# A change to a kernel

A Trainium2 kernel in Tile for eight cores. Each change is traced through the code before it is run; then its result is given, and at the end why.

## The inputs

From the reference program:

~~~python
D_MODEL = 1024
BATCH = 1
SEQ = 512
DEPTH = 1
CHUNK = 64
D_RNN = 1024
RNN_BLOCKS = 16
RNN_BLOCK_DIM = D_RNN // RNN_BLOCKS
CONV_WIDTH = 4
LRU_C = 8.0
N_HEADS = 16
N_KV_HEADS = 4
HEAD_DIM = 64
D_ATTN = N_HEADS * HEAD_DIM
D_KV = N_KV_HEADS * HEAD_DIM
IDX_HEADS = 8
IDX_DIM = 64
TOPK_MAX = 256
D_FF = 4 * D_MODEL
N_BRANCHES = 2
EPS = 1e-6
SPLITS = (D_RNN, D_RNN, D_ATTN, D_KV, D_KV, IDX_HEADS * IDX_DIM, IDX_DIM, IDX_HEADS, N_BRANCHES * D_MODEL)
D_IN = D_RNN + D_RNN + D_ATTN + D_KV + D_KV + IDX_HEADS * IDX_DIM + IDX_DIM + IDX_HEADS + N_BRANCHES * D_MODEL
kernel_name = "hybrid_rglru_dsa_block"
_drawn_inputs = setup_float32
def setup_float32(seed: int = 0) -> dict:
    key = jax.random.key(0)
    ks = jax.random.split(key, 24)
    f32 = jnp.float32
    def nrm(k, shape, scale):
        return jax.random.normal(k, shape, f32) * scale
    a0 = jax.random.uniform(ks[9], (DEPTH, D_RNN), f32, 0.9, 0.999) ** (1.0 / LRU_C)
    rg_lambda = jnp.log(a0) - jnp.log1p(-a0)
    return {
        "x": nrm(ks[0], (BATCH, SEQ, D_MODEL), 1.0),
        "norm1_w": 1.0 + nrm(ks[1], (DEPTH, D_MODEL), 0.02),
        "w_in": nrm(ks[2], (DEPTH, D_MODEL, D_IN), D_MODEL ** -0.5),
        "conv_w": nrm(ks[3], (DEPTH, CONV_WIDTH, D_RNN), CONV_WIDTH ** -0.5),
        "conv_b": nrm(ks[4], (DEPTH, D_RNN), 0.02),
        "rg_wa": nrm(ks[5], (DEPTH, RNN_BLOCKS, RNN_BLOCK_DIM, RNN_BLOCK_DIM), RNN_BLOCK_DIM ** -0.5),
        "rg_ba": nrm(ks[6], (DEPTH, D_RNN), 0.02),
        "rg_wx": nrm(ks[7], (DEPTH, RNN_BLOCKS, RNN_BLOCK_DIM, RNN_BLOCK_DIM), RNN_BLOCK_DIM ** -0.5),
        "rg_bx": nrm(ks[8], (DEPTH, D_RNN), 0.02),
        "rg_lambda": rg_lambda,
        "q_norm_w": 1.0 + nrm(ks[10], (DEPTH, HEAD_DIM), 0.02),
        "k_norm_w": 1.0 + nrm(ks[11], (DEPTH, HEAD_DIM), 0.02),
        "idx_k_norm_w": 1.0 + nrm(ks[12], (DEPTH, IDX_DIM), 0.02),
        "w_o_rnn": nrm(ks[13], (DEPTH, D_RNN, D_MODEL), D_RNN ** -0.5),
        "w_o_attn": nrm(ks[14], (DEPTH, D_ATTN, D_MODEL), D_ATTN ** -0.5),
        "gate_b": nrm(ks[15], (DEPTH, N_BRANCHES, D_MODEL), 0.02),
        "w_out": nrm(ks[16], (DEPTH, D_MODEL, D_MODEL), D_MODEL ** -0.5),
        "norm2_w": 1.0 + nrm(ks[17], (DEPTH, D_MODEL), 0.02),
        "w_ff_in": nrm(ks[18], (DEPTH, D_MODEL, D_FF), D_MODEL ** -0.5),
        "w_ff_out": nrm(ks[19], (DEPTH, D_FF, D_MODEL), D_FF ** -0.5),
    }
def setup_float32(seed=0):
    import zlib
    import numpy as np
    out = dict(_drawn_inputs(seed))
    spreads = {}
    factors = {'norm1_w': 4.131,
     'rg_ba': 8.0,
     'rg_bx': 8.0,
     'q_norm_w': 8.0,
     'k_norm_w': 8.0,
     'idx_k_norm_w': 7.249,
     'gate_b': 8.0,
     'norm2_w': 9.116}
    for name, (base, spread) in spreads.items():
        noise = np.random.default_rng([zlib.crc32(name.encode()), seed]).standard_normal(out[name].shape)
        drawn = base * np.exp(spread * noise) if base else spread * noise
        out[name] = __import__('jax').numpy.asarray(drawn.astype(out[name].dtype))
    for name, factor in factors.items():
        out[name] = (out[name] * factor).astype(out[name].dtype)
    return out
def setup_inputs():
    return {k: jnp.asarray(v).astype(jnp.bfloat16) for k, v in setup_float32(0).items()}
~~~

## The kernel

This version passes the check below. Parts that the changes do not touch are left out, as marked.

~~~python
import ml_dtypes
import numpy as np
import concourse.bass as bass
from concourse import mybir
from concourse.kernels.custom_comms.mesh import (
    tile_mesh_allgather_device, tile_mesh_alltoall_device, tile_mesh_einops_device)
BF = mybir.dt.bfloat16
F32 = mybir.dt.float32
ACT = mybir.ActivationFunctionType
ALU = mybir.AluOpType
AX = mybir.AxisListType
CORES = ("core_a", "core_b", "hbm")
GROUPS = [list(range(8))]
EPS = 1e-6
def input_shard_spec():
    return {
        "x": (None, CORES, None),
        "conv_w": (None, None, CORES),
        "conv_b": (None, CORES),
        "rg_wa": (None, CORES, None, None),
        "rg_ba": (None, CORES),
        "rg_wx": (None, CORES, None, None),
# ... lines 23 to 27 left out
    }
def _constants():
    ident = np.eye(128, dtype=np.float32)
    misc = np.kron(np.eye(16), np.full((4, 4), 1.0 / 1024)).astype(np.float32)
    sel = np.zeros((128, 4, 64), np.float32)
    for rt in range(128):
        for f in range(4):
            sel[rt, f, (rt % 16) * 4 + f] = 1.0
    key = np.arange(512)
    vis = np.zeros((8, 512), np.float32)
    for c in range(8):
        vis[c] = np.where(key < 64 * (c + 1), -key * 1e-20, -1e30)
    return ident.astype(ml_dtypes.bfloat16), misc, vis, sel.reshape(128, 256).astype(ml_dtypes.bfloat16)
def kernel(tc, ins, outs):
# ... lines 42 to 45 left out
    d_misc = nc.inline_tensor(misc_np, name="c_misc")
    d_sel = nc.inline_tensor(sel_np, name="c_sel")
    d_vis = nc.inline_tensor(vis_np, name="c_vis")
    w_in = ins["w_in"][0]
    def gather(dst, src, pattern, stream):
        tile_mesh_allgather_device(tc, dst, src, pattern, replica_groups=GROUPS, stream=stream)
    with (
# ... lines 53 to 58 left out
    ):
        def P(shape, dt=F32, tag="a", bufs=None):
            return psp.tile(shape, dt, name="ps_" + tag, tag=tag, bufs=bufs or {"a": 5, "t": 2, "acc": 1}[tag])
        def ins_of(i):
            return i.ins if hasattr(i, "ins") else i
        def after(i, on, why):
            tc.add_manual_dep(ins_of(i), ins_of(on).name,
                              mybir.DependencyInfo(mybir.DependencyClass.Sync, mybir.DependencyReason.DATA), reason=why)
        def kp(src):
            return src.rearrange("(k p) c -> p k c", p=128)
        xo = act.tile([64, 1024], BF, name="xo", tag="xo")
        nc.sync.dma_start(out=xo[:], in_=ins["x"][0])
        vecA = cst.tile([16, 128], BF, name="vecA")
        nc.vector.memset(vecA[:], 0.0)
        nc.scalar.dma_start(out=vecA[0:8, :], in_=ins["norm1_w"][0].rearrange("(a b) -> a b", b=128))
        identb = cst.tile([128, 128], BF, name="identb")
# ... lines 75 to 77 left out
        w_ik = wts.tile([128, 8, 72], BF, name="w_ik")
        nc.sync.dma_start(out=w_ik[:], in_=kp(w_in[:, 4096:4168]))
        lamc = cst.tile([128, 1], BF, name="lamc")
        nc.scalar.dma_start(out=lamc[:], in_=ins["rg_lambda"][:].rearrange("o (p c) -> p (o c)", c=1))
        w_iq = [wts.tile([128, 8, 256], BF, name=f"w_iq{h}", tag=f"w_iq{h}") for h in range(2)]
        for hf in range(2):
            nc.sync.dma_start(out=w_iq[hf][:], in_=kp(w_in[:, 3584 + hf * 256:3840 + hf * 256]))
        w_kv = wts.tile([128, 8, 512], BF, name="w_kv", tag="s8a")
        nc.sync.dma_start(out=w_kv[:], in_=kp(w_in[:, 3072:3584]))
        vecB = cst.tile([32, 128], BF, name="vecB")
# ... lines 88 to 94 left out
        for r0, nm in ((18, "k_norm_w"), (19, "q_norm_w")):
# ... lines 96 to 99 left out
        vis = cst.tile([128, 256], F32, name="vis")
        for hf in range(2):
# ... lines 102 to 104 left out
        for nm in ("rg_wa", "rg_wx"):
            t = wts.tile([128, 128], BF, name="bd_" + nm)
# ... lines 107 to 110 left out
        ones = cst.tile([128, 1], F32, name="ones")
        nc.vector.memset(ones[:], 1.0)
        nhalf = cst.tile([128, 8], F32, name="nhalf")
        nc.vector.memset(nhalf[:], -0.5)
        zer = cst.tile([1, 640], BF, name="zer")
        nc.vector.memset(zer[:], 0.0)
        blk = cst.tile([128, 2], F32, name="blk")
# ... lines 118 to 120 left out
        lst = act.tile([128, 129], F32, name="lst")
        nc.vector.memset(lst[:, 0:1], 3.0e38)
        identf = cst.tile([128, 128], F32, name="identf")
        nc.vector.tensor_copy(identf[:], identb[:])
        foldm = cst.tile([128, 64], F32, name="foldm")
        nc.vector.tensor_tensor(foldm[:], identf[:, 0:64], identf[:, 64:128], ALU.add)
        wps = P([128, 512], tag="acc")
        def warm(n):
            for _ in range(n):
                nc.tensor.matmul(wps[:, 0:128], lhsT=identb[:], rhs=identb[:], start=True, stop=True)
        xps = P([128, 8, 64], BF, tag="t")
# ... lines 132 to 136 left out
        vt = cst.tile([128, 16], F32, name="vt")
        nc.vector.tensor_copy(vt[:], vps[:])
        nw1, iw_n = vt[:, 0:8], vt[:, 8:9]
        o32 = act.tile([128, 8, 64], F32, name="o32", tag="o32")
        oh = act.tile([128, 8, 64], BF, name="oh")
        ol = act.tile([128, 8, 64], BF, name="ol")
        nc.vector.tensor_tensor(o32[:], xps[:], nw1.unsqueeze(2).to_broadcast([128, 8, 64]), ALU.mult)
        nc.vector.tensor_copy(oh[:], o32[:])
        w_ikd = wts.tile([128, 8, 128], BF, name="w_ikd")
        for hf in range(2):
            nc.vector.tensor_copy(w_ikd[:, :, hf * 64:(hf + 1) * 64], w_ik[:, :, 0:64])
        nc.vector.tensor_tensor(ol[:], o32[:], oh[:], ALU.subtract)
        junk = wrk.tile([128, 1024], BF, name="junk", tag="raw")
        sso = act.tile([64, 1], F32, name="sso")
        nc.scalar.activation(junk[0:64, :], xo[:], ACT.Square, accum_out=sso[:])
        st2 = act.tile([64, 2], F32, name="st2")
        nc.vector.tensor_scalar(st2[:, 0:1], sso[:], 1.0 / 1024, EPS, ALU.mult, ALU.add)
        ep2 = act.tile([128, 1], F32, name="ep2")
# ... lines 155 to 160 left out
        sqk = act.tile([64, 64], F32, name="sqk")
        nc.scalar.activation(sqk[:], ikps[0:64, :], ACT.Square)
        ikw = act.tile([128, 64], F32, name="ikw")
        nc.vector.tensor_scalar(ikw[:], ikps[:], iw_n, None, ALU.mult)
        sps = P([64, 1])
        nc.tensor.matmul(sps[:], lhsT=sqk[:], rhs=blk[0:64, 0:1], start=True, stop=True)
        nc.vector.tensor_tensor(st2[:, 1:2], sps[:], ep2[0:64, :], ALU.add)
        rs2 = act.tile([64, 2], F32, name="rs2")
        nc.gpsimd.tensor_tensor(rs2[:], st2[:], nhalf[0:64, 0:2], ALU.pow)
        sp1 = act.tile([128, 4], F32, name="sp1")
        nc.scalar.activation(sp1[:, 0:1], lamc[:], ACT.Abs)
        nc.scalar.activation(sp1[:, 1:2], sp1[:, 0:1], ACT.Exp, scale=-1.0)
        nc.scalar.activation(sp1[:, 2:3], sp1[:, 1:2], ACT.Ln, bias=1.0)
        nc.scalar.activation(sp1[:, 1:2], sp1[:, 0:1], ACT.Exp, scale=-1.0)
        xoT = act.tile([128, 8, 64], BF, name="xoT")
        nc.scalar.copy(xoT[:], xps[:])
        iqps = [P([128, 2, 64], tag="t"), P([128, 2, 64])]
        def iq_cols(c):
            for n, (k, r) in enumerate([(k, r) for k in range(8) for r in (oh, ol)]):
                nc.tensor.matmul(iqps[c // 2][:, c % 2, :], lhsT=w_iq[c // 2][:, k, c % 2 * 128:c % 2 * 128 + 128],
                                 rhs=r[:, k, :], start=(n == 0), stop=(n == 15))
# ... lines 182 to 187 left out
        ik32 = act.tile([128, 64], F32, name="ik32")
        nc.vector.tensor_tensor(ik32[:], ikw[:], rob[1][:], ALU.mult)
        iko = act.tile([128, 2, 64], BF, name="iko")
        nc.vector.tensor_copy(iko[:, 0, :], ik32[:])
        e0last = nc.vector.tensor_tensor(iko[:, 1, :], ik32[:], iko[:, 0, :], ALU.subtract)
        ika = act.tile([128, 2, 512], BF, name="ika")
        gather(ika[:], iko[:], "R p a c -> S p a (R c)", "e0")
        robs = act.tile([128, 64], F32, name="robs")
        nc.scalar.copy(robs[:], rob[0][:])
        ho = act.tile([128, 8, 64], BF, name="ho")
        nc.vector.tensor_tensor(ho[:], o32[:], robs[:].unsqueeze(1).to_broadcast([128, 8, 64]), ALU.mult)
        hT = act.tile([128, 8, 512], BF, name="hT", tag="hT")
        gather(hT[:], ho[:], "R p k c -> S p k (R c)", "e0b")
        chain = []
        def wload(t, src, on=None):
            d = nc.sync.dma_start(out=t, in_=src)
            if len(chain) >= 3:
                after(d, chain[-3], "few loads in flight")
            if on is not None:
                after(d, on, "load order")
            chain.append(d)
        def wcol(name, off, n, on=None):
            t = wts.tile([128, 8, n], BF, name=name)
            wload(t[:], kp(w_in[:, bass.ds(pid * n + off, n)]), on)
            return t
        def wrows(name, src, kt, n, pieces, on=None, tag=None):
            t = wts.tile([128, kt, n], BF, name=name, tag=tag or name)
            z = kt // pieces
            for i in range(pieces):
                wload(t[:, i * z:(i + 1) * z, :], kp(src)[:, i * z:(i + 1) * z, :], on)
            return t
        w_rx = wcol("w_rx", 0, 128, e0last)
        w_q = [wrows(f"w_q{h}", w_in[:, 2048 + h * 512:2560 + h * 512], 8, 512, 2, e0last) for h in range(2)]
        w_rg = wcol("w_rg", 1024, 128)
        w_g = wcol("w_g", 4168, 256)
        w_oa = wrows("w_oa", ins["w_o_attn"][0], 8, 1024, 4)
        w_or = wrows("w_or", ins["w_o_rnn"][0], 8, 1024, 4)
        w_out = wrows("w_out", ins["w_out"][0], 8, 1024, 4)
        blk4 = cst.tile([64, 64], F32, name="blk4")
        wload(blk4[:], d_misc[:])
        sel = cst.tile([128, 4, 64], BF, name="sel")
        wload(sel[:].rearrange("p a b -> p (a b)"), d_sel[:])
        for c in range(1, 4):
            iq_cols(c)
        iqh = act.tile([128, 4, 64], BF, name="iqh")
        iql = act.tile([128, 4, 64], BF, name="iql")
        for h in range(2):
            hsl = slice(2 * h, 2 * h + 2)
            nc.scalar.copy(iqh[:, hsl, :], iqps[h][:])
            nc.vector.tensor_tensor(iql[:, hsl, :], iqps[h][:], iqh[:, hsl, :], ALU.subtract)
        accs = act.tile([128, 512], F32, name="accs", tag="accs")
        for j in range(4):
# ... lines 240 to 244 left out
            if j == 0:
                iwps = P([64, 8], tag="t")
                for n, (k, r) in enumerate([(k, r) for k in range(8) for r in (oh, ol)]):
                    nc.tensor.matmul(iwps[:], lhsT=r[:, k, :], rhs=w_ik[:, k, 64:72], start=(n == 0), stop=(n == 15))
                iw2 = act.tile([128, 4], F32, name="iw2")
                iwr = iwps[:].rearrange("p (j t) -> p j t", t=2)
                nc.vector.tensor_copy(iw2[0:64, :], iwr[:, :, 0])
                nc.vector.tensor_copy(iw2[64:128, :], iwr[:, :, 1])
                nc.vector.tensor_scalar(sp1[:, 3:4], lamc[:], -1.0, 0.0, ALU.mult, ALU.max)
                sp4 = act.tile([128, 2], F32, name="sp4")
                nc.vector.tensor_scalar(sp4[:, 0:1], sp1[:, 2:3], sp1[:, 3:4], 4.0, ALU.add, ALU.mult)
                nc.vector.tensor_scalar(sp4[:, 1:2], sp4[:, 0:1], -1.0, None, ALU.mult)
            if j == 1:
                vps2 = P([128, 32], BF, tag="t")
                nc.tensor.transpose(vps2[:], vecB[:], identb[0:32, 0:32])
                vtB = cst.tile([128, 32], F32, name="vtB")
                nc.scalar.copy(vtB[:], vps2[:])
                cw = vtB[:, 8:12]
                dg = cst.tile([128, 4, 128], BF, name="dg")
# ... lines 264 to 269 left out
            else:
                rl = wrk.tile([128, 512], F32, name="rl", tag="raw")
                nc.scalar.activation(rl[:], sp[:], ACT.Relu)
                nc.vector.scalar_tensor_tensor(accs[:], rl[:], iw2[:, j:j + 1], accs[:], ALU.mult, ALU.add)
        kvps = P([128, 2, 64], tag="t")
        for c in range(2):
            for n, (k, r) in enumerate([(k, r) for k in range(8) for r in (oh, ol)]):
                nc.tensor.matmul(kvps[:, c, :], lhsT=w_kv[:, k, c * 128:(c + 1) * 128], rhs=r[:, k, :],
                                 start=(n == 0), stop=(n == 15))
        cps = P([128, 256])
        for hf in range(2):
            nc.tensor.matmul(cps[hf * 64:(hf + 1) * 64, :], lhsT=foldm[:], rhs=accs[:, hf * 256:(hf + 1) * 256],
                             start=True, stop=True)
        sc = act.tile([128, 256], F32, name="sc")
        nc.vector.tensor_tensor(sc[:], cps[:], vis[:], ALU.add)
        wk = act.tile([128, 256], F32, name="wk")
        def rounds(lo, hi):
            for r in range(lo, hi):
                cur = sc if r == 0 else wk
                m8 = lst[:, 1 + 8 * r:9 + 8 * r]
                nc.vector.max(m8, cur[:])
                if r < 15:
                    nc.vector.match_replace(wk[:], m8, cur[:], -3.0e38)
        rounds(0, 11)
        nw2, cb, kw = vtB[:, 0:8], vtB[:, 12:13], vtB[:, 18:19]
        hb = cst.tile([128, 5], F32, name="hb")
        nc.gpsimd.tensor_scalar(hb[:], vtB[:, 13:18], 0.5, None, ALU.mult)
        qw = cst.tile([128, 1], F32, name="qw")
        nc.gpsimd.tensor_scalar(qw[:], vtB[:, 19:20], -0.125, None, ALU.mult)
        def sums(raw, nch, dup, nm):
            sq = act.tile([128, nch, 64], F32, name="sq" + nm, tag="n0" + nm)
            nc.scalar.activation(sq[:], raw[:], ACT.Square)
            n2 = 1 if dup else 2
            s_ps = P([128, nch // 2, n2], tag="t")
            for j in range(nch // 2):
                if dup:
                    nc.tensor.matmul(s_ps[:, j, :], lhsT=sq[0:64, 2 * j:2 * j + 2, :].rearrange("p a b -> p (a b)"),
                                     rhs=blk[0:64, 0:1], start=True, stop=True)
                else:
                    nc.tensor.matmul(s_ps[:, j, :], lhsT=sq[:, 2 * j:2 * j + 2, :].rearrange("p a b -> p (a b)"),
                                     rhs=blk[:], start=True, stop=True)
            f = act.tile([128, nch // 2 * n2], F32, name="f" + nm)
            nc.scalar.activation(f[:], s_ps[:].rearrange("p a b -> p (a b)"), ACT.Identity, bias=ep2[:, 0:1])
            fr = act.tile([128, nch // 2, n2], F32, name="fr" + nm)
            nc.gpsimd.tensor_tensor(fr[:].rearrange("p a b -> p (a b)"), f[:], nhalf[:, 0:nch // 2 * n2], ALU.pow)
            return fr
        def bcast(fr, nch, dup):
            b_ps = P([128, nch, 64])
            for j in range(nch // 2):
                dst = b_ps[:, 2 * j:2 * j + 2, :].rearrange("p a b -> p (a b)")
                if dup:
                    nc.tensor.matmul(dst, lhsT=fr[:, j, 0:1].to_broadcast([128, 128]), rhs=identf[:], start=True, stop=True)
                else:
                    for gl in range(2):
                        nc.tensor.matmul(dst[gl * 64:(gl + 1) * 64, :], lhsT=fr[:, j, gl:gl + 1].to_broadcast([128, 64]),
                                         rhs=identf[:], start=True, stop=True)
            return b_ps
        def qbcast(fr):
            return bcast(fr, 8, False)
        def apply(raw, fr, nch, dup, wvec, hi, lo, nm):
            b_ps = bcast(fr, nch, dup)
            bs = act.tile([128, nch, 64], F32, name="bs" + nm, tag="n0" + nm)
            nc.scalar.activation(bs[:], b_ps[:], ACT.Copy, scale=wvec)
            n32 = act.tile([128, nch, 64], F32, name="n32" + nm)
            nc.gpsimd.tensor_tensor(n32[:], raw[:], bs[:], ALU.mult)
            nc.scalar.copy(hi, n32[:])
            return nc.gpsimd.tensor_tensor(lo, n32[:], hi, ALU.subtract)
        def proj(w, c=0):
            ps = P([128, 512])
            for k in range(8):
                nc.tensor.matmul(ps[:], lhsT=w[:, k, c * 128:(c + 1) * 128], rhs=hT[:, k, :], start=(k == 0), stop=(k == 7))
            return ps
        kraw = act.tile([128, 2, 2, 64], F32, name="kraw")
        for d in range(2):
            for e in range(2):
                nc.scalar.copy(kraw[d * 64:(d + 1) * 64, :, e, :], kvps[e * 64:(e + 1) * 64, :, :])
        rps = proj(w_rx)
        kr4 = kraw[:].rearrange("p a b c -> p (a b) c")
        qraw = act.tile([128, 8, 64], F32, name="qraw", tag="qraw")
        def q_half(hf):
            qps = P([128, 4, 64])
            for j in range(4):
                for n, (k, r) in enumerate([(k, r) for k in range(8) for r in (oh, ol)]):
                    nc.tensor.matmul(qps[:, j, :], lhsT=w_q[hf][:, k, j * 128:(j + 1) * 128],
                                     rhs=r[:, k, :], start=(n == 0), stop=(n == 15))
            return qps
        rx = act.tile([128, 515], BF, name="rx")
        nc.gpsimd.memset(rx[:, 0:3], 0.0)
        nc.scalar.copy(rx[:, 3:515], rps[:])
        qp0 = q_half(0)
        nc.scalar.copy(qraw[:, 0:4, :], qp0[:])
        frk = sums(kr4, 4, True, "k")
        vvps = P([128, 2, 64], tag="t")
        for c in range(2):
            for k in range(8):
                nc.tensor.matmul(vvps[:, c, :], lhsT=w_kv[:, k, 256 + c * 128:384 + c * 128], rhs=ho[:, k, :],
                                 start=(k == 0), stop=(k == 7))
        xcp = P([128, 512])
        for j in range(4):
            nc.tensor.matmul(xcp[:], lhsT=dg[:, j, :], rhs=rx[:, j:j + 512], start=(j == 0), stop=(j == 3))
        xcb = act.tile([128, 512], BF, name="xcb")
        nc.scalar.activation(xcb[:], xcp[:], ACT.Identity, bias=cb)
        vo = act.tile([128, 2, 64], BF, name="vo")
        nc.scalar.copy(vo[:], vvps[:])
        vT = act.tile([128, 2, 512], BF, name="vT")
        gather(vT[:], vo[:], "R p a c -> S p a (R c)", "e1v")
        qp1 = q_half(1)
        kvs = act.tile([128, 2, 4, 64], BF, name="kvs")
        apply(kr4, frk, 4, True, kw, kvs[:, 0], kvs[:, 1], "k")
        kva = act.tile([128, 8, 512], BF, name="kva")
        gather(kva[:], kvs[:].rearrange("p a b c -> p (a b) c"), "R p a c -> S p a (R c)", "e1k")
        nc.scalar.copy(qraw[:, 4:8, :], qp1[:])
        frq = sums(qraw, 8, False, "q")
        ths = []
        for b in range(2):
            ps = P([128, 512])
            nc.tensor.matmul(ps[:], lhsT=bd[b][:], rhs=xcb[:], start=True, stop=True)
            th = act.tile([128, 512], F32, name=f"th{b}", tag=f"th{b}")
            nc.scalar.activation(th[:], ps[:], ACT.Tanh, bias=hb[:, b:b + 1], scale=0.5)
            ths.append(th)
        ga = act.tile([128, 512], F32, name="ga", tag="ga")
        nc.scalar.activation(ga[:], ths[0][:], ACT.Exp, scale=sp4[:, 1:2], bias=sp4[:, 1:2])
        gt = act.tile([128, 512], F32, name="gt", tag="gt")
        nc.scalar.activation(gt[:], ths[0][:], ACT.Tanh, scale=sp4[:, 0:1], bias=sp4[:, 0:1])
        g1 = act.tile([128, 512], F32, name="g1", tag="g1")
        nc.scalar.activation(g1[:], ga[:], ACT.Square)
        ix = act.tile([128, 512], F32, name="ix")
        nc.vector.scalar_tensor_tensor(ix[:], ths[1][:], 1.0, xcb[:], ALU.add, ALU.mult)
        rounds(11, 13)
        nc.vector.scalar_tensor_tensor(g1[:], g1[:], 1.0, gt[:], ALU.add, ALU.mult)
        rounds(13, 16)
        a2a = act.tile([128, 8, 3, 64], BF, name="a2a")
        gps = proj(w_rg)
        qh = act.tile([128, 8, 64], BF, name="qh")
        ql = act.tile([128, 8, 64], BF, name="ql")
        sq_ps = qbcast(frq)
        gate = act.tile([128, 512], F32, name="gate")
        nc.scalar.copy(gate[:], gps[:])
        x2 = act.tile([128, 512], F32, name="x2")
        nc.scalar.activation(x2[:], gps[:], ACT.Square)
        gp0 = proj(w_g, 0)
        bsq = act.tile([128, 8, 64], F32, name="bsq", tag="n0q")
        nc.scalar.activation(bsq[:], sq_ps[:], ACT.Copy, scale=qw[:, 0:1])
        n32q = act.tile([128, 8, 64], F32, name="n32q")
        nc.gpsimd.tensor_tensor(n32q[:], qraw[:], bsq[:], ALU.mult)
        gp1 = proj(w_g, 1)
        for b, ps in enumerate((gp0, gp1)):
            t = wrk.tile([128, 512], F32, name="gth", tag="raw")
            nc.scalar.activation(t[:], ps[:], ACT.Tanh, bias=hb[:, 3 + b:4 + b], scale=0.5)
            if b == 0:
                nc.scalar.copy(qh[:], n32q[:])
                nc.gpsimd.tensor_tensor(ql[:], n32q[:], qh[:], ALU.subtract)
            nc.gpsimd.tensor_scalar(a2a[:, :, 1 + b, :], t[:].rearrange("p (s t) -> p s t", s=8), 0.5, 0.5, ALU.mult, ALU.add)
        nc.scalar.activation(g1[:], g1[:], ACT.Sqrt, scale=1.0 / 16)
        nc.gpsimd.tensor_tensor(ix[:], ix[:], g1[:], ALU.mult)
        nc.gpsimd.tensor_scalar(x2[:], x2[:], 0.044715, 1.0, ALU.mult, ALU.add)
        nc.gpsimd.tensor_tensor(x2[:], x2[:], gate[:], ALU.mult)
        vps3 = P([128, 4, 2, 128], BF, tag="t")
        for c in range(2):
            for i in range(4):
                nc.tensor.transpose(vps3[:, i, c, :], vT[:, c, i * 128:(i + 1) * 128], identb[:])
        vk = act.tile([128, 4, 4, 64], BF, name="vk")
        LG = ["o32", "accs", "qraw", "n0q", "xo"]
        lgs = []
        def logits(j):
            g = j // 2
            sp = P([128, 512])
            for n, (a, b) in enumerate(((qh, 0), (qh, 4), (ql, 0))):
                for gl in range(2):
                    sl = slice(gl * 64, (gl + 1) * 64)
                    nc.tensor.matmul(sp[sl, :], lhsT=a[sl, j, :], rhs=kva[sl, b + g, :], start=(n == 0), stop=(n == 2))
            if j < 5:
                lg = act.tile([128, 512], F32, name=f"lg{j}", tag=LG[j])
                nc.scalar.copy(lg[:], sp[:])
                lgs.append(lg)
            else:
                lgs.append(sp)
        for j in range(5):
            logits(j)
            if j == 1:
                nc.scalar.copy(vk[:].rearrange("p a b c -> p (a b c)"), vps3[:].rearrange("p a b c -> p (a b c)"))
        nc.scalar.activation(x2[:], x2[:], ACT.Tanh, scale=0.7978845608028654)
        lb = act.tile([64, 129], F32, name="lb")
        nc.vector.tensor_copy(lb[:], lst[64:128, :])
        mn = act.tile([64, 129], F32, name="mn")
        nc.vector.tensor_tensor(mn[:], lst[0:64, :], lb[:, ::-1], ALU.min)
        thr = act.tile([128, 1], F32, name="thr")
        nc.vector.tensor_reduce(thr[0:64, :], mn[:], AX.X, ALU.max)
        nc.vector.tensor_scalar(thr[64:128, :], thr[0:64, :], -1.0e29, None, ALU.max)
        nc.vector.tensor_scalar(thr[0:64, :], thr[0:64, :], -1.0e29, None, ALU.max)
        mask = act.tile([128, 512], BF, name="mask")
# ... lines 461 to 471 left out
        def s_max(j):
            nm = wrk.tile([128, 1], F32, name="nm", bufs=4)
            ml = wrk.tile([128, 512], F32, name="ml", bufs=2)
            nc.vector.tensor_tensor_reduce(ml[:], lgs[j][:], mask[:], op0=ALU.add, op1=ALU.min, scale=1.0, scalar=3.0e38,
                                           accum_out=nm[:])
            st[j].update(nm=nm, ml=ml)
        def s_exp(j):
            pe = wrk.tile([128, 512], BF, name="pe", bufs=3)
            den = wrk.tile([128, 1], F32, name="den", bufs=4)
            nc.scalar.activation(pe[:], st[j]["ml"][:], ACT.Exp, bias=st[j]["nm"][:, 0:1], scale=-1.0, accum_out=den[:])
            st[j].update(pe=pe, den=den)
        def s_norm(j):
            rd = wrk.tile([128, 1], F32, name="rd", bufs=4)
            nc.vector.reciprocal(rd[:], st[j]["den"][:])
            pb = wrk.tile([128, 512], BF, name="pb", bufs=3)
            nc.vector.tensor_scalar(pb[:], st[j]["pe"][:], rd[:, 0:1], None, ALU.mult)
            st[j]["pb"] = pb
        def s_tr(j):
            tps = P([128, 4, 128], BF, tag="t")
            for t in range(4):
                nc.tensor.transpose(tps[:, t, :], st[j]["pb"][:, t * 128:(t + 1) * 128], identb[:])
            st[j]["tps"] = tps
        def s_pv(j):
            ops2 = P([128, 64])
            for gl in range(2):
                sl = slice(gl * 64, (gl + 1) * 64)
                for t in range(4):
                    nc.tensor.matmul(ops2[sl, :], lhsT=vk[:, t, j // 2, :], rhs=st[j]["pT"][:, t, sl],
                                     start=(t == 0), stop=(t == 3))
            st[j]["o"] = ops2
        def s_ot(j):
            ops2 = st[j]["o"]
            oT = wrk.tile([128, 64], BF, name="oT", bufs=3)
            nc.vector.tensor_copy(oT[:], ops2[:])
            st[j]["oT"] = oT
        def s_wo(j):
            for c in range(8):
                nc.tensor.matmul(pap[:, c, :], lhsT=w_oa[:, j, c * 128:(c + 1) * 128], rhs=st[j]["oT"][:], start=False, stop=False)
        hs = act.tile([128, 512], F32, name="hs", tag="th0")
        a2r = act.tile([128, 8, 3, 64], BF, name="a2r")
        mr = act.tile([128, 8, 64], F32, name="mr", tag="th1")
        def s_pT(j):
            pT = wrk.tile([128, 4, 128], BF, name="pT", bufs=3)
            nc.scalar.copy(pT[:], st[j]["tps"][:])
            st[j]["pT"] = pT
        s_max(0)
        for i in range(12):
            if i < 8:
                s_exp(i)
            if 2 <= i < 10:
                s_pT(i - 2)
                s_pv(i - 2)
            if 1 <= i < 9:
                s_norm(i - 1)
            if i + 1 < 8:
                s_max(i + 1)
            if 3 <= i < 11:
                s_ot(i - 3)
            if 1 <= i < 9:
                s_tr(i - 1)
            if i == 0:
                nc.vector.tensor_tensor_scan(hs[:], ga[:], ix[:], 0.0, ALU.mult, ALU.add)
                nc.vector.scalar_tensor_tensor(x2[:], x2[:], 1.0, gate[:], ALU.add, ALU.mult)
                nc.gpsimd.tensor_tensor(a2a[:, :, 0, :], hs[:].rearrange("p (s t) -> p s t", s=8),
                                        x2[:].rearrange("p (s t) -> p s t", s=8), ALU.mult)
                tile_mesh_alltoall_device(tc, a2r[:].rearrange("p r a b -> p r (a b)"),
                                          a2a[:].rearrange("p r a b -> p r (a b)"), replica_groups=GROUPS, stream="e2")
            if i == 5:
                prp = P([128, 8, 64])
# ... lines 541 to 548 left out
            if 4 <= i < 12:
                s_wo(i - 4)
        nc.tensor.matmul(papf, lhsT=zer[:, 0:128], rhs=zer[:, 128:640], start=False, stop=True)
        w_f1 = wrows("w_f1", ins["w_ff_in"][0], 8, 512, 2, None, "s8a")
        oph = []
        for h in range(2):
            op = P([128, 4, 64])
            nc.tensor.matmul(op[:].rearrange("p a b -> p (a b)"), lhsT=identb[:],
                             rhs=xoT[:, h * 4:(h + 1) * 4, :].rearrange("p a b -> p (a b)"), start=True, stop=False)
            oph.append(op)
        mgs = []
        for h in range(2):
            hsl = slice(h * 4, (h + 1) * 4)
            ma = act.tile([128, 4, 64], F32, name=f"ma{h}")
            nc.vector.tensor_tensor(ma[:].rearrange("p (r i) t -> p r i t", i=2), pap[:, hsl, :].rearrange("p (r i) t -> p r i t", i=2),
                                    a2r[:, 4 + 2 * h:6 + 2 * h, 1:3, :], ALU.mult)
            mg = act.tile([128, 4, 64], BF, name=f"mg{h}")
            nc.vector.tensor_tensor(mg[:], mr[:, hsl, :], ma[:], ALU.add)
            mgs.append(mg)
        x1p = act.tile([128, 2, 256], F32, name="x1p", tag="ga")
        h2a = []
        for kh in range(2):
            for h in range(2):
# ... lines 572 to 575 left out
                if kh == 1:
                    nc.tensor.matmul(oph[h][:].rearrange("p a b -> p (a b)"), lhsT=zer[:, 0:128], rhs=zer[:, 128:384],
                                     start=False, stop=True)
                    x1w = act.tile([128, 4, 64], BF, name=f"x1w{h}")
                    nc.vector.tensor_tensor(x1w[:], oph[h][:], nw2[:, h * 4:(h + 1) * 4].unsqueeze(2).to_broadcast([128, 4, 64]),
                                            ALU.mult)
                    ha = wts.tile([128, 4, 512], BF, name=f"h2a{h}", tag=f"w_iq{h}")
                    gather(ha[:], x1w[:], "R p k c -> S p k (R c)", f"e3{h}")
                    h2a.append(ha)
        w_f2 = wrows("w_f2", ins["w_ff_out"][0], 4, 1024, 2, None, "w_q0")
        for h in range(2):
            for par in range(2):
                nc.scalar.copy(x1p[:, par, :].rearrange("p (t f) -> p f t", f=4)[:, 2 * h:2 * h + 2, :], oph[h][:, par::2, :])
        x1t = act.tile([64, 4, 2, 128], F32, name="x1t", tag="g1")
        for par in range(2):
# ... lines 591 to 594 left out
        sq4 = act.tile([64, 4], F32, name="sq4")
        for c in range(4):
            jk = wrk.tile([64, 256], F32, name="jk", bufs=1)
            nc.scalar.activation(jk[:], x1t[:, c].rearrange("p a b -> p (a b)"), ACT.Square, accum_out=sq4[:, c:c + 1])
        ff = [act.tile([128, 512], BF, name=f"ff{f}") for f in range(4)]
# ... lines 600 to 606 left out
        for f in range(4):
            for hh in range(2):
                hc = slice(hh * 256, (hh + 1) * 256)
                rl = wrk.tile([128, 256], BF, name="frl")
                nc.scalar.activation(rl[:], fps[f][:, hc], ACT.Relu)
                nc.vector.tensor_tensor(ff[f][:, hc], rl[:], rl[:], ALU.mult)
        alls = wts.tile([64, 4, 8, 256], BF, name="alls", tag="w_oa")
        outv = out[0].rearrange("(r c t) (f n) -> c t f r n", r=8, c=4, f=4)
        recvs = []
        rcvs = wts.tile([128, 4, 1024], BF, name="rcvs", tag="w_q1")
        def finish(c):
            sp = P([64, 256], tag="t")
            for f in range(4):
                nc.tensor.matmul(sp[:], lhsT=sel[:, f, :], rhs=recvs[c][:, f * 256:(f + 1) * 256], start=(f == 0), stop=(f == 3))
            fin = act.tile([64, 256], BF, name=f"fin{c}")
            nc.vector.scalar_tensor_tensor(fin[:], sp[:], r22[:, c:c + 1], x1t[:, c].rearrange("p a b -> p (a b)"),
                                           ALU.mult, ALU.add)
            gather(alls[:, c], fin[:], "R p n -> S p R n", f"ag{c}")
            nc.sync.dma_start(out=outv[c].rearrange("t f r n -> (t f) r n"), in_=alls[:, c])
        for c in range(4):
            part = act.tile([128, 1024], BF, name=f"part{c}", tag=LG[c])
# ... lines 628 to 642 left out
            if c == 0:
                m2p = P([64, 4], tag="acc")
                nc.tensor.matmul(m2p[:], lhsT=blk4[:], rhs=sq4[:], start=True, stop=True)
                m2 = act.tile([64, 4], F32, name="m2")
                nc.vector.tensor_scalar(m2[:], m2p[:], EPS, None, ALU.add)
                r22 = act.tile([64, 4], F32, name="r22")
                nc.vector.reciprocal(r22[:], m2[:])
            if c:
                finish(c - 1)
        finish(3)
~~~

## The check

Each version is built for the chip and then run in the instruction-level simulator with its race detector on. The run must end, and the outputs must be finite and agree with the reference within bounds. A version can fail by a data race, a semaphore race, a deadlock, NaN or inf, wrong values, a read of memory that it has not written, or a refusal by the build. The simulator fills memory that was never written with NaN and refuses most reads of bytes that still belong to an earlier tile. Tile gives a tile its slot at its first write; tiles of one tag take their slots in the order in which the code first writes them, while other ready work may be reordered; a deadlock over slots is found when the kernel is built.

## Change 1, to the kernel above

~~~diff
--- before.py
+++ after.py
@@ -167,13 +167,6 @@
         nc.vector.tensor_tensor(st2[:, 1:2], sps[:], ep2[0:64, :], ALU.add)
         rs2 = act.tile([64, 2], F32, name="rs2")
         nc.gpsimd.tensor_tensor(rs2[:], st2[:], nhalf[0:64, 0:2], ALU.pow)
-        sp1 = act.tile([128, 4], F32, name="sp1")
-        nc.scalar.activation(sp1[:, 0:1], lamc[:], ACT.Abs)
-        nc.scalar.activation(sp1[:, 1:2], sp1[:, 0:1], ACT.Exp, scale=-1.0)
-        nc.scalar.activation(sp1[:, 2:3], sp1[:, 1:2], ACT.Ln, bias=1.0)
-        nc.scalar.activation(sp1[:, 1:2], sp1[:, 0:1], ACT.Exp, scale=-1.0)
-        xoT = act.tile([128, 8, 64], BF, name="xoT")
-        nc.scalar.copy(xoT[:], xps[:])
         iqps = [P([128, 2, 64], tag="t"), P([128, 2, 64])]
         def iq_cols(c):
             for n, (k, r) in enumerate([(k, r) for k in range(8) for r in (oh, ol)]):
@@ -223,10 +216,12 @@
         w_oa = wrows("w_oa", ins["w_o_attn"][0], 8, 1024, 4)
         w_or = wrows("w_or", ins["w_o_rnn"][0], 8, 1024, 4)
         w_out = wrows("w_out", ins["w_out"][0], 8, 1024, 4)
+        w_f1 = wrows("w_f1", ins["w_ff_in"][0], 8, 512, 2, None, "s8a")
+        w_f2 = wrows("w_f2", ins["w_ff_out"][0], 4, 1024, 2, None, "w_q0")
         blk4 = cst.tile([64, 64], F32, name="blk4")
-        wload(blk4[:], d_misc[:])
+        nc.gpsimd.dma_start(out=blk4[:], in_=d_misc[:])
         sel = cst.tile([128, 4, 64], BF, name="sel")
-        wload(sel[:].rearrange("p a b -> p (a b)"), d_sel[:])
+        nc.gpsimd.dma_start(out=sel[:].rearrange("p a b -> p (a b)"), in_=d_sel[:])
         for c in range(1, 4):
             iq_cols(c)
         iqh = act.tile([128, 4, 64], BF, name="iqh")
@@ -250,11 +245,9 @@
                 iwr = iwps[:].rearrange("p (j t) -> p j t", t=2)
                 nc.vector.tensor_copy(iw2[0:64, :], iwr[:, :, 0])
                 nc.vector.tensor_copy(iw2[64:128, :], iwr[:, :, 1])
-                nc.vector.tensor_scalar(sp1[:, 3:4], lamc[:], -1.0, 0.0, ALU.mult, ALU.max)
-                sp4 = act.tile([128, 2], F32, name="sp4")
-                nc.vector.tensor_scalar(sp4[:, 0:1], sp1[:, 2:3], sp1[:, 3:4], 4.0, ALU.add, ALU.mult)
-                nc.vector.tensor_scalar(sp4[:, 1:2], sp4[:, 0:1], -1.0, None, ALU.mult)
             if j == 1:
+                xoT = act.tile([128, 8, 64], BF, name="xoT")
+                nc.scalar.copy(xoT[:], xps[:])
                 vps2 = P([128, 32], BF, tag="t")
                 nc.tensor.transpose(vps2[:], vecB[:], identb[0:32, 0:32])
                 vtB = cst.tile([128, 32], F32, name="vtB")
@@ -276,10 +269,16 @@
             for n, (k, r) in enumerate([(k, r) for k in range(8) for r in (oh, ol)]):
                 nc.tensor.matmul(kvps[:, c, :], lhsT=w_kv[:, k, c * 128:(c + 1) * 128], rhs=r[:, k, :],
                                  start=(n == 0), stop=(n == 15))
+        rps = P([128, 512])
+        def rx_mm(lo, hi):
+            for k in range(lo, hi):
+                nc.tensor.matmul(rps[:], lhsT=w_rx[:, k, :], rhs=hT[:, k, :], start=(k == 0), stop=(k == 7))
+        rx_mm(0, 2)
         cps = P([128, 256])
         for hf in range(2):
             nc.tensor.matmul(cps[hf * 64:(hf + 1) * 64, :], lhsT=foldm[:], rhs=accs[:, hf * 256:(hf + 1) * 256],
                              start=True, stop=True)
+        rx_mm(2, 8)
         sc = act.tile([128, 256], F32, name="sc")
         nc.vector.tensor_tensor(sc[:], cps[:], vis[:], ALU.add)
         wk = act.tile([128, 256], F32, name="wk")
@@ -290,7 +289,7 @@
                 nc.vector.max(m8, cur[:])
                 if r < 15:
                     nc.vector.match_replace(wk[:], m8, cur[:], -3.0e38)
-        rounds(0, 11)
+        rounds(0, 12)
         nw2, cb, kw = vtB[:, 0:8], vtB[:, 12:13], vtB[:, 18:19]
         hb = cst.tile([128, 5], F32, name="hb")
         nc.gpsimd.tensor_scalar(hb[:], vtB[:, 13:18], 0.5, None, ALU.mult)
@@ -313,9 +312,9 @@
             fr = act.tile([128, nch // 2, n2], F32, name="fr" + nm)
             nc.gpsimd.tensor_tensor(fr[:].rearrange("p a b -> p (a b)"), f[:], nhalf[:, 0:nch // 2 * n2], ALU.pow)
             return fr
-        def bcast(fr, nch, dup):
-            b_ps = P([128, nch, 64])
-            for j in range(nch // 2):
+        def scaled_bcast(fr, dup, wvec, nm):
+            b_ps = P([128, 4, 64])
+            for j in range(2):
                 dst = b_ps[:, 2 * j:2 * j + 2, :].rearrange("p a b -> p (a b)")
                 if dup:
                     nc.tensor.matmul(dst, lhsT=fr[:, j, 0:1].to_broadcast([128, 128]), rhs=identf[:], start=True, stop=True)
@@ -323,17 +322,9 @@
                     for gl in range(2):
                         nc.tensor.matmul(dst[gl * 64:(gl + 1) * 64, :], lhsT=fr[:, j, gl:gl + 1].to_broadcast([128, 64]),
                                          rhs=identf[:], start=True, stop=True)
-            return b_ps
-        def qbcast(fr):
-            return bcast(fr, 8, False)
-        def apply(raw, fr, nch, dup, wvec, hi, lo, nm):
-            b_ps = bcast(fr, nch, dup)
-            bs = act.tile([128, nch, 64], F32, name="bs" + nm, tag="n0" + nm)
+            bs = act.tile([128, 4, 64], F32, name="bs" + nm, tag="n0" + nm)
             nc.scalar.activation(bs[:], b_ps[:], ACT.Copy, scale=wvec)
-            n32 = act.tile([128, nch, 64], F32, name="n32" + nm)
-            nc.gpsimd.tensor_tensor(n32[:], raw[:], bs[:], ALU.mult)
-            nc.scalar.copy(hi, n32[:])
-            return nc.gpsimd.tensor_tensor(lo, n32[:], hi, ALU.subtract)
+            return bs
         def proj(w, c=0):
             ps = P([128, 512])
             for k in range(8):
@@ -343,7 +334,6 @@
         for d in range(2):
             for e in range(2):
                 nc.scalar.copy(kraw[d * 64:(d + 1) * 64, :, e, :], kvps[e * 64:(e + 1) * 64, :, :])
-        rps = proj(w_rx)
         kr4 = kraw[:].rearrange("p a b c -> p (a b) c")
         qraw = act.tile([128, 8, 64], F32, name="qraw", tag="qraw")
         def q_half(hf):
@@ -353,33 +343,59 @@
                     nc.tensor.matmul(qps[:, j, :], lhsT=w_q[hf][:, k, j * 128:(j + 1) * 128],
                                      rhs=r[:, k, :], start=(n == 0), stop=(n == 15))
             return qps
+        frk = sums(kr4, 4, True, "k")
+        sp1 = act.tile([128, 4], F32, name="sp1")
+        nc.scalar.activation(sp1[:, 0:1], lamc[:], ACT.Abs)
+        nc.scalar.activation(sp1[:, 1:2], sp1[:, 0:1], ACT.Exp, scale=-1.0)
+        nc.scalar.activation(sp1[:, 2:3], sp1[:, 1:2], ACT.Ln, bias=1.0)
+        nc.scalar.activation(sp1[:, 1:2], sp1[:, 0:1], ACT.Exp, scale=-1.0)
+        nc.vector.tensor_scalar(sp1[:, 3:4], lamc[:], -1.0, 0.0, ALU.mult, ALU.max)
+        sp4 = act.tile([128, 2], F32, name="sp4")
+        nc.vector.tensor_scalar(sp4[:, 0:1], sp1[:, 2:3], sp1[:, 3:4], 4.0, ALU.add, ALU.mult)
+        nc.vector.tensor_scalar(sp4[:, 1:2], sp4[:, 0:1], -1.0, None, ALU.mult)
         rx = act.tile([128, 515], BF, name="rx")
         nc.gpsimd.memset(rx[:, 0:3], 0.0)
         nc.scalar.copy(rx[:, 3:515], rps[:])
-        qp0 = q_half(0)
-        nc.scalar.copy(qraw[:, 0:4, :], qp0[:])
-        frk = sums(kr4, 4, True, "k")
+        qps0, qps1 = P([128, 4, 64]), P([128, 4, 64])
+        def q_cols(hf, ps, js):
+            for j in js:
+                for n, (k, r) in enumerate([(k, r) for k in range(8) for r in (oh, ol)]):
+                    nc.tensor.matmul(ps[:, j, :], lhsT=w_q[hf][:, k, j * 128:(j + 1) * 128],
+                                     rhs=r[:, k, :], start=(n == 0), stop=(n == 15))
+        q_cols(0, qps0, (0, 1))
+        kvs = act.tile([128, 2, 4, 64], BF, name="kvs")
+        kbs = scaled_bcast(frk, True, kw, "k")
+        n32k = act.tile([128, 4, 64], F32, name="n32k")
+        nc.gpsimd.tensor_tensor(n32k[:], kr4, kbs[:], ALU.mult)
+        q_cols(0, qps0, (2, 3))
+        nc.scalar.copy(kvs[:, 0], n32k[:])
+        nc.gpsimd.tensor_tensor(kvs[:, 1], n32k[:], kvs[:, 0], ALU.subtract)
+        kva = act.tile([128, 8, 512], BF, name="kva")
+        gather(kva[:], kvs[:].rearrange("p a b c -> p (a b) c"), "R p a c -> S p a (R c)", "e1k")
+        nc.scalar.copy(qraw[:, 0:4, :], qps0[:])
         vvps = P([128, 2, 64], tag="t")
         for c in range(2):
             for k in range(8):
                 nc.tensor.matmul(vvps[:, c, :], lhsT=w_kv[:, k, 256 + c * 128:384 + c * 128], rhs=ho[:, k, :],
                                  start=(k == 0), stop=(k == 7))
-        xcp = P([128, 512])
-        for j in range(4):
-            nc.tensor.matmul(xcp[:], lhsT=dg[:, j, :], rhs=rx[:, j:j + 512], start=(j == 0), stop=(j == 3))
-        xcb = act.tile([128, 512], BF, name="xcb")
-        nc.scalar.activation(xcb[:], xcp[:], ACT.Identity, bias=cb)
+        frq0 = sums(qraw[:, 0:4, :], 4, False, "q0")
         vo = act.tile([128, 2, 64], BF, name="vo")
         nc.scalar.copy(vo[:], vvps[:])
         vT = act.tile([128, 2, 512], BF, name="vT")
         gather(vT[:], vo[:], "R p a c -> S p a (R c)", "e1v")
-        qp1 = q_half(1)
-        kvs = act.tile([128, 2, 4, 64], BF, name="kvs")
-        apply(kr4, frk, 4, True, kw, kvs[:, 0], kvs[:, 1], "k")
-        kva = act.tile([128, 8, 512], BF, name="kva")
-        gather(kva[:], kvs[:].rearrange("p a b c -> p (a b) c"), "R p a c -> S p a (R c)", "e1k")
-        nc.scalar.copy(qraw[:, 4:8, :], qp1[:])
-        frq = sums(qraw, 8, False, "q")
+        q_cols(1, qps1, range(4))
+        nc.scalar.copy(qraw[:, 4:8, :], qps1[:])
+        xcp = P([128, 512])
+        for j in range(4):
+            nc.tensor.matmul(xcp[:], lhsT=dg[:, j, :], rhs=rx[:, j:j + 512], start=(j == 0), stop=(j == 3))
+        frq1 = sums(qraw[:, 4:8, :], 4, False, "q1")
+        xcb = act.tile([128, 512], BF, name="xcb")
+        nc.scalar.activation(xcb[:], xcp[:], ACT.Identity, bias=cb)
+        qh = act.tile([128, 8, 64], BF, name="qh")
+        ql = act.tile([128, 8, 64], BF, name="ql")
+        n32q = act.tile([128, 8, 64], F32, name="n32q")
+        qb0 = scaled_bcast(frq0, False, qw[:, 0:1], "q0")
+        nc.gpsimd.tensor_tensor(n32q[:, 0:4, :], qraw[:, 0:4, :], qb0[:], ALU.mult)
         ths = []
         for b in range(2):
             ps = P([128, 512])
@@ -387,49 +403,38 @@
             th = act.tile([128, 512], F32, name=f"th{b}", tag=f"th{b}")
             nc.scalar.activation(th[:], ps[:], ACT.Tanh, bias=hb[:, b:b + 1], scale=0.5)
             ths.append(th)
+            if b == 0:
+                nc.scalar.copy(qh[:, 0:4, :], n32q[:, 0:4, :])
+                nc.gpsimd.tensor_tensor(ql[:, 0:4, :], n32q[:, 0:4, :], qh[:, 0:4, :], ALU.subtract)
+        qb1 = scaled_bcast(frq1, False, qw[:, 0:1], "q1")
+        nc.gpsimd.tensor_tensor(n32q[:, 4:8, :], qraw[:, 4:8, :], qb1[:], ALU.mult)
         ga = act.tile([128, 512], F32, name="ga", tag="ga")
         nc.scalar.activation(ga[:], ths[0][:], ACT.Exp, scale=sp4[:, 1:2], bias=sp4[:, 1:2])
         gt = act.tile([128, 512], F32, name="gt", tag="gt")
         nc.scalar.activation(gt[:], ths[0][:], ACT.Tanh, scale=sp4[:, 0:1], bias=sp4[:, 0:1])
+        nc.scalar.copy(qh[:, 4:8, :], n32q[:, 4:8, :])
+        nc.gpsimd.tensor_tensor(ql[:, 4:8, :], n32q[:, 4:8, :], qh[:, 4:8, :], ALU.subtract)
         g1 = act.tile([128, 512], F32, name="g1", tag="g1")
         nc.scalar.activation(g1[:], ga[:], ACT.Square)
-        ix = act.tile([128, 512], F32, name="ix")
-        nc.vector.scalar_tensor_tensor(ix[:], ths[1][:], 1.0, xcb[:], ALU.add, ALU.mult)
-        rounds(11, 13)
-        nc.vector.scalar_tensor_tensor(g1[:], g1[:], 1.0, gt[:], ALU.add, ALU.mult)
-        rounds(13, 16)
-        a2a = act.tile([128, 8, 3, 64], BF, name="a2a")
         gps = proj(w_rg)
-        qh = act.tile([128, 8, 64], BF, name="qh")
-        ql = act.tile([128, 8, 64], BF, name="ql")
-        sq_ps = qbcast(frq)
         gate = act.tile([128, 512], F32, name="gate")
         nc.scalar.copy(gate[:], gps[:])
         x2 = act.tile([128, 512], F32, name="x2")
         nc.scalar.activation(x2[:], gps[:], ACT.Square)
-        gp0 = proj(w_g, 0)
-        bsq = act.tile([128, 8, 64], F32, name="bsq", tag="n0q")
-        nc.scalar.activation(bsq[:], sq_ps[:], ACT.Copy, scale=qw[:, 0:1])
-        n32q = act.tile([128, 8, 64], F32, name="n32q")
-        nc.gpsimd.tensor_tensor(n32q[:], qraw[:], bsq[:], ALU.mult)
-        gp1 = proj(w_g, 1)
-        for b, ps in enumerate((gp0, gp1)):
-            t = wrk.tile([128, 512], F32, name="gth", tag="raw")
-            nc.scalar.activation(t[:], ps[:], ACT.Tanh, bias=hb[:, 3 + b:4 + b], scale=0.5)
-            if b == 0:
-                nc.scalar.copy(qh[:], n32q[:])
-                nc.gpsimd.tensor_tensor(ql[:], n32q[:], qh[:], ALU.subtract)
-            nc.gpsimd.tensor_scalar(a2a[:, :, 1 + b, :], t[:].rearrange("p (s t) -> p s t", s=8), 0.5, 0.5, ALU.mult, ALU.add)
-        nc.scalar.activation(g1[:], g1[:], ACT.Sqrt, scale=1.0 / 16)
-        nc.gpsimd.tensor_tensor(ix[:], ix[:], g1[:], ALU.mult)
+        ix = act.tile([128, 512], F32, name="ix")
+        nc.vector.scalar_tensor_tensor(ix[:], ths[1][:], 1.0, xcb[:], ALU.add, ALU.mult)
+        rounds(12, 14)
+        nc.vector.scalar_tensor_tensor(g1[:], g1[:], 1.0, gt[:], ALU.add, ALU.mult)
+        rounds(14, 16)
         nc.gpsimd.tensor_scalar(x2[:], x2[:], 0.044715, 1.0, ALU.mult, ALU.add)
         nc.gpsimd.tensor_tensor(x2[:], x2[:], gate[:], ALU.mult)
+        a2a = act.tile([128, 8, 3, 64], BF, name="a2a")
         vps3 = P([128, 4, 2, 128], BF, tag="t")
         for c in range(2):
             for i in range(4):
                 nc.tensor.transpose(vps3[:, i, c, :], vT[:, c, i * 128:(i + 1) * 128], identb[:])
         vk = act.tile([128, 4, 4, 64], BF, name="vk")
-        LG = ["o32", "accs", "qraw", "n0q", "xo"]
+        LG = ["o32", "accs", "qraw", "lg3", "xo"]
         lgs = []
         def logits(j):
             g = j // 2
@@ -444,11 +449,21 @@
                 lgs.append(lg)
             else:
                 lgs.append(sp)
-        for j in range(5):
+        def g_gate(b):
+            ps = proj(w_g, b)
+            t = wrk.tile([128, 512], F32, name="gth", tag="raw")
+            nc.scalar.activation(t[:], ps[:], ACT.Tanh, bias=hb[:, 3 + b:4 + b], scale=0.5)
+            nc.gpsimd.tensor_scalar(a2a[:, :, 1 + b, :], t[:].rearrange("p (s t) -> p s t", s=8), 0.5, 0.5, ALU.mult, ALU.add)
+        g_gate(0)
+        logits(0)
+        logits(1)
+        nc.scalar.activation(x2[:], x2[:], ACT.Tanh, scale=0.7978845608028654)
+        nc.scalar.copy(vk[:].rearrange("p a b c -> p (a b c)"), vps3[:].rearrange("p a b c -> p (a b c)"))
+        g_gate(1)
+        nc.scalar.activation(g1[:], g1[:], ACT.Sqrt, scale=1.0 / 16)
+        nc.gpsimd.tensor_tensor(ix[:], ix[:], g1[:], ALU.mult)
+        for j in range(2, 5):
             logits(j)
-            if j == 1:
-                nc.scalar.copy(vk[:].rearrange("p a b c -> p (a b c)"), vps3[:].rearrange("p a b c -> p (a b c)"))
-        nc.scalar.activation(x2[:], x2[:], ACT.Tanh, scale=0.7978845608028654)
         lb = act.tile([64, 129], F32, name="lb")
         nc.vector.tensor_copy(lb[:], lst[64:128, :])
         mn = act.tile([64, 129], F32, name="mn")
@@ -520,7 +535,6 @@
                 s_exp(i)
             if 2 <= i < 10:
                 s_pT(i - 2)
-                s_pv(i - 2)
             if 1 <= i < 9:
                 s_norm(i - 1)
             if i + 1 < 8:
@@ -529,6 +543,8 @@
                 s_ot(i - 3)
             if 1 <= i < 9:
                 s_tr(i - 1)
+            if 2 <= i < 10:
+                s_pv(i - 2)
             if i == 0:
                 nc.vector.tensor_tensor_scan(hs[:], ga[:], ix[:], 0.0, ALU.mult, ALU.add)
                 nc.vector.scalar_tensor_tensor(x2[:], x2[:], 1.0, gate[:], ALU.add, ALU.mult)
@@ -549,7 +565,6 @@
             if 4 <= i < 12:
                 s_wo(i - 4)
         nc.tensor.matmul(papf, lhsT=zer[:, 0:128], rhs=zer[:, 128:640], start=False, stop=True)
-        w_f1 = wrows("w_f1", ins["w_ff_in"][0], 8, 512, 2, None, "s8a")
         oph = []
         for h in range(2):
             op = P([128, 4, 64])
@@ -582,7 +597,6 @@
                     ha = wts.tile([128, 4, 512], BF, name=f"h2a{h}", tag=f"w_iq{h}")
                     gather(ha[:], x1w[:], "R p k c -> S p k (R c)", f"e3{h}")
                     h2a.append(ha)
-        w_f2 = wrows("w_f2", ins["w_ff_out"][0], 4, 1024, 2, None, "w_q0")
         for h in range(2):
             for par in range(2):
                 nc.scalar.copy(x1p[:, par, :].rearrange("p (t f) -> p f t", f=4)[:, 2 * h:2 * h + 2, :], oph[h][:, par::2, :])
@@ -647,6 +661,7 @@
                 nc.vector.tensor_scalar(m2[:], m2p[:], EPS, None, ALU.add)
                 r22 = act.tile([64, 4], F32, name="r22")
                 nc.vector.reciprocal(r22[:], m2[:])
-            if c:
-                finish(c - 1)
-        finish(3)
+            if c == 2:
+                finish(0)
+        for c in range(1, 4):
+            finish(c)
~~~

### Trace

1. The hunks, in order.
 - h1 removes the early `sp1` block and the `xoT` copy of `xps` (PSUM tag "t").
 - h2 moves the `w_f1` loads (tag "s8a") and `w_f2` loads (tag "w_q0") to after `w_out`; `blk4` and `sel` load from gpsimd.
 - h3 puts the `xoT` copy under `j == 1` and drops the `sp4` lines there.
 - h4 allocates `rps` early and runs `rx_mm(0, 2)`, the `cps` matmuls, then `rx_mm(2, 8)`.
 - h5, h9 regroup `rounds` into 0-12, 12-14, 14-16.
 - h6 turns `bcast`/`apply` into `scaled_bcast` over 4 chunks.
 - h7 reorders the K, Q and V paths, places `sp1`/`sp4`, and puts gather e1k before e1v.
 - h8 splits the Q normalisation in halves, with tags n0q0 and n0q1.
 - h9 also gives `lg3` its own tag and adds `g_gate`.
 - h10 moves `s_pv` behind `s_tr`.
 - h11 moves `finish(0)` to c == 2 and the rest after the loop.

2. h1 and h3, tag "t" (2 slots). Can the longer life of `xps` starve the tag? `xps` holds one slot and `iqps[0]` the other. `iqps[0]` is read by the copies into `iqh` and `iql` for h = 0, before the j loop, so `iwps` at j = 0 finds a slot. `iwps` is read by the two `iw2` copies. `vps2` follows `nc.scalar.copy(xoT[:], xps[:])`. Some PSUM tiles in between (`vps`, `ikps`, `rob`) are allocated in left-out lines. If one used "t" it could be delayed, but the `xoT` copy needs only `xps`, written long before, so it is ready work whatever those lines hold. No cycle shows. The first reader of `xoT` is the `op` matmul, far later.

3. h1 and h7, `sp1`. Columns 0, 1 and 2 are written on ScalarE from `lamc`, column 3 on VectorE, then `sp4[:, 0:1]` reads columns 2 and 3. The `Exp(scale=-1.0)` into column 1 precedes the `Ln` that reads it. `sp4` is complete before `ga` and `gt` read it. Formulas are unchanged.

4. h2, slots. `w_f1` needs the slot of `w_kv`, yet `w_kv` is still to be read by the `kvps` and `vvps` matmuls, written later. Does the load overwrite live weights, or wait for ever? A tile's release depends on all its accessors, so the load waits for `vvps`. `vvps` needs `w_kv` (loaded at the start), `ho`, and a "t" slot. On TensorE ahead of it stand `rx_mm` (needs `w_rx`, `hT`), `sums` for K, `q_cols(0, ...)` (needs `w_q[0]`) and the K broadcast. All those loads stand ahead of `w_f1` on the sync queue, and gather e0b is traced ahead of them too.

5. Step 4 continued, `w_f2`. It needs `w_q[0]` free: its readers are `q_cols(0, qps0, (0, 1))` and `(2, 3)`, whose operands are `oh`, `ol` and `w_q[0]`. Shape 4 x 1024 bf16 = 8192 bytes equals 8 x 512 bf16. The chain rule ties `w_f1` piece 0 to `w_out` piece 1, three loads back; that is backward only.

6. Does anything those readers need sit behind the stalled loads? `blk4` and `sel` do not; they are first read in the final stage. Gather e1k may use the sync queue (its body is not printed). Even queued behind `w_f1`, it is not needed by `vvps`: `kva` is first read in `logits`. Gather e1v needs `vvps`, not the reverse. So the wait ends.

7. h2, the gpsimd loads. `blk4` is F32 [64, 64], as `d_misc` is kron of 16 x 4; `sel` is bf16 from a bf16 constant. No cast or transpose, so a plain load is legal from that queue. The Trainium skill's page "DMA: Bandwidth & Descriptors" warns that only the full increment means the data landed; Tile generates that wait for the reading matmuls.

8. h4, PSUM. `rps` accumulates k = 0, 1, then the two `cps` matmuls with `start=True` run, then k = 2..7. Does the start clear the open group? The page "PSUM — Partial Sum Buffer" limits the clear to the output's own bank and quadrants, and two live tiles never share a bank. `rps` is [128, 512] F32, a whole bank; `cps` is in another. The partial sum survives.

9. Tag "a" (5 slots) by first write: `rps`, `cps`, `qps0`, K broadcast, `qps1`, `xcp`, q0 broadcast, th0, th1, q1 broadcast, `gps`, gate 0, logits 0, 1, gate 1, logits 2 to 4. Although `qps1` is created beside `qps0`, its first write follows the K broadcast. Each is read by one or two ScalarE or VectorE instructions whose operands are in no later "a" tile: `sc` frees `cps`, `rx` frees `rps`, `qraw` frees `qps0` and `qps1`, `xcb` frees `xcp`. At most a few are live. Tag "t" runs `kvps`, K sums, `vvps`, q0 sums, q1 sums, `vps3`; each is likewise drained.

10. `qps0` columns: groups j = 0, 1 close at n = 15, the broadcast writes another bank, then j = 2, 3 start. The start clears bits, not data; the finished columns stay and are not added to again. The copy reads all four columns afterwards.

11. h6 and h8, indices. `frq0` is [128, 2, 2]; j = 0, 1 cover chunks 0..3 of `qraw`, and for gl = 0, 1 the matmul writes dst rows gl*64..gl*64+63 over 128 columns. That matches `sums`, where row (a b) of chunk pair j holds one sum per 64-row half. `frq1` does the same for chunks 4..7. `qb0` multiplies `qraw[:, 0:4, :]`, `qb1` multiplies `qraw[:, 4:8, :]`. With K, nch = 4 as before. Tag n0q0 holds `sq`, then `bs`: `sq` is read by the sums before `bs` is written. GpSimd operands (`kr4`, `kbs`, `n32k`, `kvs`, `n32q`, `qraw`) all lie in SBUF.

12. `qh` and `ql` halves: `logits(0)` to `(3)` read chunks 0..3, `logits(4)` the second half; both are written earlier. `lg2` takes `qraw`'s slot after both multiplies. `part3` takes tag "lg3" after `s_max(3)`, 1024 bf16 = 2048 bytes, the size of `lg3`.

13. Space. The old n0q was 2 KiB; n0q0 and n0q1 are 1 KiB each, and "lg3" adds 2 KiB. Net growth is about 2 KiB per partition; pool depths are left out, so no total can be formed.

14. h5 and h9. Rounds 0..11, 12, 13, 14, 15 each run once; r = 15 skips the replace. `g1` goes Square, add-multiply, Sqrt, then `ix *= g1`, before the scan. `x2` goes Square, GpSimd polynomial, times `gate`, Tanh. `vk` copies `vps3` after its transposes and before any `s_pv`. All 24 blocks of `a2a` are written before the all-to-all: `g_gate` writes 1 and 2, the scan product 0.

15. h10. i = 2: `s_pT(0)` drains `tps` of 0, `s_norm(1)`, `s_tr(1)`, `s_pv(0)`. i = 5: `s_ot(2)` reads the output of `s_pv(2)` from i = 4; `s_tr(4)`, `s_pv(3)`, then `prp`. i = 9: `s_pv(7)`; i = 10: `s_ot(7)`; i = 11: `s_wo(7)`. The `tps` ring of 2 always has the older one drained first, and `pT` depth 3 suffices.

16. h11. `finish(0)` at c = 2 needs `recvs[0]` and `r22` (made at c = 0); 1, 2 and 3 run after the loop. Every chunk finishes once. Lines 628 to 642, which fill `recvs`, are left out; the printed `finish` reads only its own index, and every core has the same order.

17. Weighing: no printed line gives a fault. The riskiest access is the `w_f1` load into the slot of `w_kv`, traced ahead of its last reads; it is closed by the `vvps` matmuls, whose operands `w_kv` and `ho` do not depend on that load. Residual doubt rests on slot pressure in left-out lines and the 2 KiB of growth. The forecast is a pass.

Verdict before the run: it passes the check (chance of passing: 85 in 100).

### Result

The version passed the check.

## Why change 1 passed

A near version deadlocked:

~~~text
concourse.bass_interp.DeadlockException: Deadlock detected!
Tile rcvs_1501 (needed by I-1517, InstRemoteDMABroadcastHostgenTriggerAnt from custom_comms/mesh.py::135) is waiting for a slot of tag 'w_q1' of pool 'wts' (bufs=1); all of that tag's slots are held by w_q1_300.
Tile ps_t_661 (needed by I-662, InstMatmult from kernel.py::306) is waiting for a slot of tag 't' of pool 'ps' (bufs=2); all of that tag's slots are held by ps_t_169, ps_t_642.
Tile alls_1500 (needed by I-1577, InstRemoteDMABroadcastHostgenTriggerAnt from custom_comms/mesh.py::135) is waiting for a slot of tag 'w_oa' of pool 'wts' (bufs=1); all of that tag's slots are held by w_oa_307.
[cut]
~~~

From that version to this one:

~~~diff
--- before.py
+++ after.py
@@ -247,4 +247,6 @@
                 nc.vector.tensor_copy(iw2[64:128, :], iwr[:, :, 1])
             if j == 1:
+                xoT = act.tile([128, 8, 64], BF, name="xoT")
+                nc.scalar.copy(xoT[:], xps[:])
                 vps2 = P([128, 32], BF, tag="t")
                 nc.tensor.transpose(vps2[:], vecB[:], identb[0:32, 0:32])
@@ -564,6 +566,4 @@
                 s_wo(i - 4)
         nc.tensor.matmul(papf, lhsT=zer[:, 0:128], rhs=zer[:, 128:640], start=False, stop=True)
-        xoT = act.tile([128, 8, 64], BF, name="xoT")
-        nc.scalar.copy(xoT[:], xps[:])
         oph = []
         for h in range(2):
~~~

Pool tag "t" has two slots, and the K/V/Q part needs both at once. `vvps` takes one, then `frq0 = sums(...)` asks for another for `s_ps`, and only afterwards is `nc.scalar.copy(vo[:], vvps[:])` written. The other slot is free because `xps` is released by `nc.scalar.copy(xoT[:], xps[:])`, placed under `j == 1`, long before.

In the near version that copy stood after the attention loop. Up to `vvps`, the printed "t" tiles (`iqps[0]`, `iwps`, `vps2`, `kvps`, the K `s_ps`) each have their readers written before the next, so one slot served them. At the Q sums, one slot did not. The message says `ps_t_661`, needed by matmul I-662, waits while `ps_t_169` and `ps_t_642` hold both slots. Likely 169 is `xps`, 642 is `vvps`, and 661 is the q0 `s_ps`: sixteen matmuls, a tile and an activation fit between 642 and 661. The lines on `rcvs`, `alls` and their holders are likely later work queued behind it.

The rule comes from the message: a tile waits while all slots of its tag are held. The code shows the overlap. Copies that could have freed a slot were not issued first. The original kernel copied `xps` early too, and wrote the `vo` copy before its Q sums.

On a chip. No chip run of this version is shown, and a pass in the simulator leaves that open.

The trace in hindsight. The forecast was right. Step 2 came nearest: it took up the longer life of `xps`. Its words "it is ready work whatever those lines hold" hold for its operands but do not guarantee that it is issued in time: in the near version the same copy, with the same operands, was not issued and the slot likely stayed held. The copy's written place frees it.

Step 9 lists `vvps` and q0 sums as drained but misses that the `vo` copy is written after the q0 sums, so the two overlap. Step 17 ranked the `w_f1` load first, not this slot. Other recounted numbers agree with the code.

Steps 2, 13 and 16 touch left-out lines. The result settles the doubt over slot pressure and the 2 KiB growth for the build.

To carry over. When a change inside a `tc.manual_schedule` region moves the last read of a PSUM tile later, or puts a new allocation of its tag before another tile's reader, count the tiles of that tag live together in written order against its slots, and do not count on a ready copy being hoisted on an engine that the region lists.
